# A change to a kernel

A Trainium2 kernel in raw Bass. Each change is traced through the code before it is run; then its result is given, and at the end why.

## The inputs

From the reference program:

~~~python
D_MODEL = 1024
BATCH = 1
SEQ = 128
DEPTH = 2
DEC_BATCH = 1
DEC_SEQ = 256
PAST_LEN = 128
GRID_W = 64
HEAD_DIM = 64
NA_HEADS = 4
NA_WIDTH = NA_HEADS * HEAD_DIM
NA_WIN_ROWS = 8
NA_WIN_COLS = 16
NA_QBLK_COLS = 16
NA_KBLK_COLS = NA_QBLK_COLS + NA_WIN_COLS
SC_WIDTH = 256
DA_HEADS = 4
DA_DIM = 64
DA_QK_WIDTH = 2 * DA_HEADS * DA_DIM
DA_V_WIDTH = DA_HEADS * 2 * DA_DIM
MIX_WIDTH = NA_WIDTH + SC_WIDTH + DA_V_WIDTH
IN_WIDTH = 3 * NA_WIDTH + 3 * SC_WIDTH + 2 * DA_QK_WIDTH + DA_V_WIDTH
IN_SPLITS = (NA_WIDTH, 2 * NA_WIDTH, 3 * NA_WIDTH,
             3 * NA_WIDTH + SC_WIDTH, 3 * NA_WIDTH + 2 * SC_WIDTH, 3 * NA_WIDTH + 3 * SC_WIDTH,
             3 * NA_WIDTH + 3 * SC_WIDTH + DA_QK_WIDTH, 3 * NA_WIDTH + 3 * SC_WIDTH + 2 * DA_QK_WIDTH)
QBLK = 128
ROPE_BASE = 10000.0
N_EXPERTS = 16
N_EXPERT_GROUPS = 4
EXPERTS_PER_GROUP = N_EXPERTS // N_EXPERT_GROUPS
TOP_K = 2
D_EXPERT = 256
DEEPNORM_ALPHA = (2 * DEPTH) ** 0.25
LN_EPS = 1e-5
def setup_inputs(seed: int = 0) -> dict:
    key = jax.random.key(seed)
    def nrm(i, shape, std):
        return jax.random.normal(jax.random.fold_in(key, i), shape, jnp.float32) * std
    D = D_MODEL
    return {
        "x_prompt": nrm(0, (BATCH, SEQ, D), 1.0),
        "x_sample": nrm(1, (DEC_BATCH, DEC_SEQ, D), 1.0),
        "cache_na_k": nrm(2, (DEC_BATCH, DEPTH, PAST_LEN, NA_HEADS, HEAD_DIM), 1.0),
        "cache_na_v": nrm(3, (DEC_BATCH, DEPTH, PAST_LEN, NA_HEADS, HEAD_DIM), 1.0),
        "cache_da_k": nrm(4, (DEC_BATCH, DEPTH, PAST_LEN, 2 * DA_HEADS, DA_DIM), 1.0),
        "cache_da_v": nrm(5, (DEC_BATCH, DEPTH, PAST_LEN, DA_HEADS, 2 * DA_DIM), 1.0),
        "c": nrm(6, (DEC_BATCH, D), 1.0),
        "c_ctx": nrm(7, (D,), 1.0),
        "w_mod": nrm(8, (DEPTH, D, 6 * D), 0.5 * D ** -0.5),
        "b_mod": nrm(9, (DEPTH, 6 * D), 0.02),
        "w_in": nrm(10, (DEPTH, D, IN_WIDTH), D ** -0.5),
        "na_rel_bias": nrm(11, (DEPTH, NA_HEADS, 2 * NA_WIN_ROWS - 1, 2 * NA_WIN_COLS - 1), 0.1),
        "sc_conv_w": nrm(12, (DEPTH, 3, SC_WIDTH), 3 ** -0.5),
        "sc_conv_b": nrm(13, (DEPTH, SC_WIDTH), 0.02),
        "da_lambda": nrm(14, (DEPTH, 4, DA_DIM), 0.1),
        "da_norm_g": 1.0 + nrm(15, (DEPTH, 2 * DA_DIM), 0.02),
        "w_out": nrm(16, (DEPTH, MIX_WIDTH, D), DEEPNORM_BETA * MIX_WIDTH ** -0.5),
        "ln1_g": 1.0 + nrm(17, (DEPTH, D), 0.02),
        "ln1_b": nrm(18, (DEPTH, D), 0.02),
        "w_router": nrm(19, (D, N_EXPERTS), D ** -0.5),
        "b_router": nrm(20, (N_EXPERTS,), 0.01),
        "moe_w1": nrm(21, (DEPTH, N_EXPERTS, D, D_EXPERT), D ** -0.5),
        "moe_w3": nrm(22, (DEPTH, N_EXPERTS, D, D_EXPERT), D ** -0.5),
        "moe_w2": nrm(23, (DEPTH, N_EXPERTS, D_EXPERT, D), DEEPNORM_BETA * D_EXPERT ** -0.5),
        "ln2_g": 1.0 + nrm(24, (DEPTH, D), 0.02),
        "ln2_b": nrm(25, (DEPTH, D), 0.02),
    }
def setup_inputs(seed=0):
    import zlib
    import numpy as np
    out = dict(_drawn_inputs(seed))
    spreads = {}
    factors = {'cache_na_k': 7.546,
     'cache_na_v': 6.631,
     'na_rel_bias': 64.0,
     'sc_conv_b': 30.94,
     'da_lambda': 4.216,
     'da_norm_g': 28.77,
     'b_router': 2.704}
    for name, (base, spread) in spreads.items():
        noise = np.random.default_rng([zlib.crc32(name.encode()), seed]).standard_normal(out[name].shape)
        drawn = base * np.exp(spread * noise) if base else spread * noise
        out[name] = __import__('jax').numpy.asarray(drawn.astype(out[name].dtype))
    for name, factor in factors.items():
        out[name] = (out[name] * factor).astype(out[name].dtype)
    return out
~~~

## The kernel

This version passes the check below. Parts that the changes do not touch are left out, as marked.

~~~python
from contextlib import ExitStack
import numpy as np
import concourse.bass as bass
from concourse import mybir
ALU = mybir.AluOpType
ACT = mybir.ActivationFunctionType
AX = mybir.AxisListType
F32 = mybir.dt.float32
BF16 = mybir.dt.bfloat16
U32 = mybir.dt.uint32
P = 128
D = 1024
KC = D // P
DEPTH = 2
TILES = 3
T = TILES * P
LAT = 2 * P
GRID_W = 64
DA_HEADS = 4
NA_HEADS = 4
DH = 64
E = 16
# ... lines 23 to 29 left out
SCALE = DH ** -0.5
# ... lines 31 to 39 left out
COLS = BLOCKS + 1
# ... lines 41 to 44 left out
VALUES = 3
# ... lines 46 to 54 left out
SLOT_BANK = {"A": 0, "B": 2, "C": 4, "D": 6, "E": 7}
STEPS = [("da", h, t) for h in range(DA_HEADS) for t in range(TILES)] + \
        [("na", h, t) for h in range(NA_HEADS) for t in range(TILES)]
N_STEPS = len(STEPS)
MIX_DELAY = 4
# ... lines 60 to 68 stand in the diff
            order.append(("rope", n - 1))
    return order
def projected(n):
    return (n % VALUES, n // VALUES) if n < KEY0 else (VALUES + (n - KEY0) // 2, (n - KEY0) % 2)
# ... lines 73 to 78 stand in the diff
    jobs += [(("score", 0), "A"), (("score", 1), "B")]
    mixes = 0
    for i, (kind, h, t) in enumerate(STEPS):
        if i + 2 < N_STEPS:
            jobs.append((("score", i + 2), "ABC"[(i + 2) % 3]))
        jobs.append((("probT", i), "D"))
        if i > 0:
            last, g, u = STEPS[i - 1]
            if u == 0:
                jobs.append((("out", last, g), "E"))
            if last == "da" and u == 2:
                jobs.append((("mod", 2 + g), "D"))
        if mixes < DA_HEADS and i == 3 * mixes + 2 + MIX_DELAY:
            jobs.append((("mixT", mixes), "D"))
# ... lines 93 to 99 stand in the diff
    for name, slot in jobs:
        assert name not in plan, name
        plan[name] = (slot, turn[slot])
        turn[slot] += 1
    return plan, turn
def hybrid_step_kernel(nc, walls, experts_in, x_in, cond_in, cache_in, bias_in, conv_in, lam_in, lamc_in, gain_in,
                       ln_in, router_in, brouter_in, bmod_in, bmod1_in, const_in,
                       y_prompt, y_sample, new_na_k, new_na_v, new_da_k, new_da_v):
    plan, turns = psum_plan()
# ... lines 109 to 111 left out
    with ExitStack() as ctx:
        def sb(name, shape, dt=F32):
            return ctx.enter_context(nc.sbuf_tensor(name, shape, dt))
        def sem(name):
            return ctx.enter_context(nc.semaphore(name))
# ... lines 117 to 127 left out
        bias = attn[:, 0:1536].rearrange("p (h s c) -> p h s c", h=NA_HEADS, s=6)
        probs = attn[:, 1536:3840].rearrange("p (b m k) -> p b m k", b=3, m=2)
        probT = attn[:, 3840:4608].rearrange("p (b k t) -> p b k t", b=2, k=3)
        mod2_b = attn[:, 0:4096].rearrange("p (c v d) -> p c v d", c=2, v=2)
        gate_b = sb("gate_b", [P, 2, D])
        ln_b = sb("ln_b", [P, 2, D])
        wide = sb("wide", [P, 1280])
        mrow = sb("mrow", [P, 4, 256])
        bmod1 = sb("bmod1", [P, DEPTH, 2, KC])
        modT = sb("modT", [P, 2, 2, KC])
# ... lines 138 to 160 left out
        stats = sb("stats", [P, 6, 2, 6])
        mv = sb("mv", [P, 6, 2])
        lnv = sb("lnv", [P, 6, 3])
        half = sb("half", [P, 4])
# ... lines 165 to 177 left out
        psum = ctx.enter_context(nc.psum_tensor("psum", [P, 8, 512], F32))
# ... lines 179 to 183 left out
        xn = act_a
        h2 = shared[:, 0:3072].rearrange("p (t d) -> p t d", t=TILES)
        mix = tail[:, 0:TILES * D].rearrange("p (c t) -> p c t", c=8)
        hT = act_b.rearrange("p (k t) -> p k t", k=KC)
# ... lines 188 to 198 left out
        full = {s: sem(f"full_{s}") for s in SLOT_BANK}
        free = {s: sem(f"free_{s}") for s in SLOT_BANK}
# ... lines 201 to 204 left out
        ln_in_s = sem("ln_in")
# ... lines 206 to 219 stand in the diff
        max_ready, prob_ready, av_done = sem("max_ready"), sem("prob_ready"), sem("av_done")
        ms_ready, rms_ready, on_ready, mix_sc = sem("ms_ready"), sem("rms_ready"), sem("on_ready"), sem("mix_sc")
        y_half = sem("y_half")
        h2_ready, h2_stored = sem("h2_ready"), sem("h2_stored")
# ... lines 224 to 239 left out
        def bank(name, n=1):
            b = SLOT_BANK[plan[name][0]]
            return psum[:, b:b + n, :] if n > 1 else psum[:, b, :]
        def claim(eng, L, name):
            slot, turn = plan[name]
            eng.wait_ge(free[slot], L * turns[slot] + turn + 1)
        def produced(ins, name):
            ins.then_inc(full[plan[name][0]], 1)
        def await_product(eng, L, name):
            slot, turn = plan[name]
            eng.wait_ge(full[slot], L * turns[slot] + turn + 1)
        def read_out(ins, name):
            ins.then_inc(free[plan[name][0]], 1)
        def await_read(eng, L, name):
            slot, turn = plan[name]
            eng.wait_ge(free[slot], L * turns[slot] + turn + 2)
        def before_last(L):
            return L.with_bounds(min_val=0, max_val=DEPTH - 2)
        def chain(eng, done):
            at = [0]
            def restart():
                at[0] = 0
                eng.sem_clear(done)
            def link(ins):
                at[0] += 1
                ins.then_inc(done, 1)
# ... lines 266 to 272 stand in the diff
        psD_a, psD_g = (psD.rearrange("p (j v f) -> p j v f", j=2, v=2)[:, :, v, :] for v in range(2))
        passed = {e: sem(f"passed_{e}") for e in ("sp", "pe", "act", "pool")}
        def stop_here(eng, name):
            eng.sem_inc(passed[name], 1)
        block = ctx.enter_context(nc.Block())
        @block.sync
        def _(sp):
# ... lines 280 to 283 left out
            sp.dma_start(bmod1[:, :, :, :], bmod1_in).then_inc(const_in_s, 16)
# ... lines 285 to 290 left out
            with sp.Fori(0, DEPTH) as L:
# ... lines 292 to 326 left out
                for r in range(2, E):
# ... lines 328 to 339 left out
                    with sp.Else():
                        if r >= BUFS:
                            sp.wait_ge(down_full, used)
                        sp.sem_inc(up_in[q], 16)
                        sp.sem_inc(down_in[q], 16)
        @block.tensor
        def _(pe):
# ... lines 347 to 354 left out
            def mod_vector(L, v):
                claim(pe, L, ("mod", v))
                column_groups(bank(("mod", v))[:, 0:256], range(4), lambda g: item(L, MODS0 + 4 * (v - 2) + g))
                pe.drain().then_inc(full[plan[("mod", v)][0]], 1)
# ... lines 359 to 371 left out
            def first_mods_T(layer):
                pe.wait_ge(mod1_rows, layer + 1)
                for v in range(2):
                    for c in range(2):
                        ins = pe.transpose(ps_mod1T[:, v, c, :], mrow1[:, v, c * P:(c + 1) * P], ident)
                ins.then_inc(mod1T_full, 1)
# ... lines 378 to 380 left out
            def project(L, n, w):
# ... lines 382 to 385 left out
                if n < KEY0 and n % VALUES == 0:
                    await_read(pe, L, ("hT", part))
# ... lines 388 to 400 left out
            def rope(L, c):
                await_read(pe, L, ("proj", KEY0 + c))
                claim(pe, L, ("rope", c))
                src = kT[:, c, :] if c < 4 else qT[:, c - 4, :]
                ins = pe.matmul(bank(("rope", c))[:, 0:LAT], swap, src[:, P:P + LAT], start=True, stop=True)
                produced(ins, ("rope", c))
            def score(L, i):
                kind, h, t = STEPS[i]
# ... lines 409 to 431 left out
            def prob_transposes(L, i):
                kind, h, t = STEPS[i]
# ... lines 434 to 436 left out
            def attend(L, i):
                kind, h, t = STEPS[i]
# ... lines 439 to 598 left out
            for s in SLOT_BANK:
                pe.sem_inc(free[s], 1)
            for s in (moe_done, up_full, hidT_full, down_full):
                pe.sem_inc(s, 1)
            pe.sem_inc(xT_full, 2)
# ... lines 604 to 607 left out
            with pe.Fori(0, DEPTH) as L:
                w = {}
                for kind, n in projection_order():
                    if kind == "hT":
                        pe.wait_ge(pre_xn, 3 * L + n + 1)
                        claim(pe, L, (kind, n))
# ... lines 614 to 620 stand in the diff
                transposes("cacheT", 6, lambda c: cache[:, c * P:(c + 1) * P])
                for n in range(KEY0 + 9, KEY0 + 12):
                    await_read(pe, L, ("proj", n))
                claim(pe, L, "kout")
# ... lines 625 to 628 left out
                for i, (kind, h, t) in enumerate(STEPS):
# ... lines 630 to 636 left out
                    if mixes < DA_HEADS and i == 3 * mixes + 2 + MIX_DELAY:
                        pe.wait_ge(on_ready, 4 * L + mixes + 1)
                        claim(pe, L, ("mixT", mixes))
                        transposes(("mixT", mixes), 3, lambda k: on[:, k, :])
                        mixes += 1
                attend(L, N_STEPS - 1)
# ... lines 643 to 663 stand in the diff
                place = bank("place")
                for t in range(TILES):
                    for s in range(t + 1):
                        pe.matmul(place[:, t * E:(t + 1) * E], ones if s < t else utri, maskb[:, s * E:(s + 1) * E],
                                  start=(s == 0), stop=(s == t), skip_group_check=True)
                for t in range(TILES):
# ... lines 670 to 675 stand in the diff
                    ins = pe.matmul(bank("index")[:, 0:2 * COLS], sel[:, n, :],
                                    where[:, n, :, :].rearrange("p a b -> p (a b)"),
                                    start=(n == 0), stop=(n == 2 * TILES - 1))
                produced(ins, "index")
# ... lines 680 to 690 left out
        def _(act):
            restart, link = chain(act, act_done)
            copy = ACT.Copy
            def pre_normalise(layer, t):
# ... lines 695 to 714 stand in the diff
                piece, piece_half = PIECES[item]
                await_product(act, L, name)
                if piece in V_COL:
                    col = V_COL[piece] + 256 * piece_half
                    ins = act.activation(v_sb[:, part, col:col + 256], bank(name)[:, 0:256], copy)
                elif piece in KCH:
                    ins = act.activation(kT[:, KCH[piece] + 2 * piece_half + part, 0:T], bank(name)[:, 0:T], copy)
                else:
                    ins = act.activation(qT[:, QCH[piece] + 2 * piece_half + part, :], bank(name)[:, 0:T], copy,
                                         scale=SCALE if piece in ("daq", "naq") else 1.0)
# ... lines 725 to 727 left out
            act.activation(conds[:, 0, :, :], condv[:, :, :], ACT.Exp, scale=-1.0).then_inc(cond_exp, 1)
            for s in (xT_ready, up_exp, hidT_ready):
                act.sem_inc(s, 1)
            act.sem_inc(yo_ready, 2)
            act.sem_inc(yo_stored, 64)
# ... lines 733 to 746 stand in the diff
                act.activation(lams[:, 2:4], lams[:, 0:2], ACT.Exp).then_inc(lam_exp, 1)
                await_product(act, L, "cacheT")
                read_out(act.activation(kT[:, :, 384:512], bank("cacheT", 2).rearrange("p a b -> p (a b)")[:, 0:768]
                                        .rearrange("p (c t) -> p c t", c=6), copy), "cacheT")
                await_product(act, L, "kout")
# ... lines 752 to 757 left out
                def exps(i):
                    kind, h, t = STEPS[i]
                    nk = P if t == 0 else 384
                    act.wait_ge(max_ready, N_STEPS * L + i + 1)
                    if i >= 3:
                        await_product(act, L, ("probT", i - 3))
                    n = 2 if kind == "da" else 1
                    for m in range(n):
                        src = bank(("score", i), 2)[:, m, 0:nk]
# ... lines 767 to 769 left out
                def probT_out(i):
                    kind, h, t = STEPS[i]
                    n = 1 if t == 0 else 3
                    name = ("probT", i)
                    await_product(act, L, name)
# ... lines 775 to 778 left out
                def head_out(i):
                    kind, h, t = STEPS[i]
                    name = ("out", kind, h)
                    await_product(act, L, name)
# ... lines 783 to 794 left out
                def mod_store(h):
                    act.wait_ge(mrow_ready, 4 * L + h + 1)
                    for c in range(2):
                        act.dma_start(mod_d[c, h, :].rearrange("(g n) -> g n", g=4),
                                      mrow[c:c + 97:32, h, :]).then_inc(mod_stored, 16)
                exps(0)
                mixes = 0
                for i in range(N_STEPS):
# ... lines 803 to 809 left out
                    if mixes < DA_HEADS and i == 3 * mixes + 2 + MIX_DELAY:
                        name = ("mixT", mixes)
                        await_product(act, L, name)
# ... lines 813 to 815 left out
                def h2T_out(t):
                    name = ("h2T", t)
                    await_product(act, L, name)
                    read_out(act.activation(hT[:, :, t * P:(t + 1) * P],
                                            bank(name, 2).rearrange("p a (b q) -> p (a b) q", q=P), copy), name)
                    act.wait_ge(h2_ready, 3 * L + t + 1)
                    act.dma_start(h2_d[t * P:(t + 1) * P, :], h2[:, t, :]).then_inc(h2_stored, 16)
                def logit_exps(t):
# ... lines 824 to 840 stand in the diff
                h2T_out(2)
# ... lines 842 to 852 left out
                def up_exps(i, half_block):
                    def exps_of(to, a):
                        act.wait_ge(up_full, i + 1)
                        act.wait_ge(hid_ready, i)
                        act.activation(to, a, ACT.Exp, scale=-1.0).then_inc(up_exp, 1)
# ... lines 858 to 870 left out
                def block_out(after, j, half_block):
                    def stored(n, pieces):
# ... lines 873 to 876 left out
                        for rows, columns, piece in pieces:
                            act.dma_start(moe_d[bass.ds(j * P, rows), columns:columns + 512], piece).then_inc(yo_stored, 16)
# ... lines 879 to 899 left out
                act.wait_ge(gates_ready, L + 1)
# ... lines 901 to 915 stand in the diff
            act.wait_ge(x_out, 48)
            act.wait_ge(state_out, 64 * DEPTH + 16)
        @block.vector
        def _(dve):
            restart, link = chain(dve, dve_done)
            tt, ts, stt = dve.tensor_tensor, dve.tensor_scalar, dve.scalar_tensor_tensor
            def norm_stats(L, n, src):
                for half_n in range(2):
# ... lines 924 to 940 stand in the diff
            link(dve.memset(tab[:, T_NONE:T_NONE + 1], 0.0))
            dve.sem_inc(hid_ready, 1)
            dve.sem_inc(gained, 1)
            dve.sem_inc(silu_step, 3)
            link(dve.memset(condT[:, :, :], 0.0))
            link(dve.memset(half[:, 0:3], -0.5))
            dve.memset(half[:, 3:4], EPS).then_inc(cond_ready, 1)
            dve.wait_ge(cond_in_s, 16)
            dve.wait_ge(cond_exp, 1)
            link(ts(conds[:, 1, :, :], conds[:, 0, :, :], 1.0, None, ALU.add))
            link(dve.reciprocal(conds[:, 0, :, :], conds[:, 1, :, :]))
# ... lines 952 to 958 stand in the diff
            def first_mods_out(layer, b):
                dve.wait_ge(mod1T_full, layer + 1)
                for c in range(2):
                    for v in range(2):
                        ins = tt(modT[:, c, v, :].rearrange("p (g h) -> p g h", h=2),
                                 ps_mod1T[:, v, :, c::32].rearrange("p h g -> p g h"),
                                 b[:, v, :].rearrange("p (g h) -> p g h", h=2), ALU.add)
                ins.then_inc(mod1_biased, 1)
                dve.wait_ge(mod1_biased, layer + 1)
                ts(modT[:, :, 1, :], modT[:, :, 1, :], 1.0, None, ALU.add).then_inc(mod1_ready, 1)
            first_mods_rows(0)
            dve.wait_ge(const_in_s, 32)
# ... lines 971 to 977 stand in the diff
            dve.tensor_copy(constb[:, 2 * P:3 * P], wide[:, P:2 * P]).then_inc(constb_ready, 1)
# ... lines 979 to 995 stand in the diff
                    dve.tensor_reduce(lams[:, a:a + 1], wide[:, 64 * a:64 * a + 64], AX.X, ALU.add).then_inc(lam_dot, 1)
                dve.wait_ge(lam_dot, 2 * L + 2)
                for c in range(8):
                    name = ("rope", c)
                    await_product(dve, L, name)
                    src = (kT[:, c, :] if c < 4 else qT[:, c - 4, :])[:, P:P + LAT]
# ... lines 1002 to 1004 left out
                    tt(src, src, wide[:, 0:LAT], ALU.add).then_inc(roped, 1)
# ... lines 1006 to 1010 left out
                def row_max(i):
                    kind, h, t = STEPS[i]
                    nk = P if t == 0 else 384
                    name = ("score", i)
                    await_product(dve, L, name)
# ... lines 1016 to 1026 left out
                def probabilities(i):
                    kind, h, t = STEPS[i]
# ... lines 1029 to 1032 left out
                    if kind == "da":
# ... lines 1034 to 1036 left out
                        stt(p[:, 0, :], p[:, 0, :], r[:, 0:1], p[:, 1, :], ALU.mult, ALU.subtract).then_inc(prob_ready, 1)
                    else:
                        link(dve.reciprocal(r[:, 0:1], rsum[:, i % 3, 0:1]))
                        ts(p[:, 0, :], p[:, 0, :], r[:, 0:1], None, ALU.mult).then_inc(prob_ready, 1)
                def head_scale(h):
                    dve.wait_ge(rms_ready, 4 * L + h + 1)
                    if h:
                        await_product(dve, L, ("mixT", h - 1))
# ... lines 1045 to 1047 left out
                    dve.sem_inc(on_ready, 1)
                def conv(c):
# ... lines 1050 to 1056 left out
                    dve.sem_inc(mix_sc, 1)
# ... lines 1058 to 1068 left out
                        head_scale(i // 3 - 1)
                def residual(t, tmp):
# ... lines 1071 to 1079 stand in the diff
                    await_product(dve, L, name)
                    ins = tt(wide[:, 0:D], bank(name, 2).rearrange("p a b -> p (a b)"), gate_b[:, min(t, 1), :], ALU.mult)
                    read_out(ins, name)
# ... lines 1083 to 1085 left out
                def last_residual(half_n):
# ... lines 1087 to 1089 left out
                    else:
                        await_product(dve, L, name)
# ... lines 1092 to 1095 left out
                    else:
                        read_out(ins, name)
                        await_read(dve, L, name)
                    link(stt(x[:, t, c], x[:, t, c], ALPHA, wide[:, c], ALU.mult, ALU.add))
                    link(dve.bn_stats(stats[:, (3 + 2 * t) % 3, half_n, :], x[:, t, c]))
                    if half_n == 1:
# ... lines 1102 to 1114 stand in the diff
                dve.wait_ge(mod2_in, 16 * (L + 1))
                modulate(0)
                first_residual(1)
                last_residual(0)
                first_gain(1)
# ... lines 1120 to 1129 stand in the diff
                    return rt[:, n, :].rearrange("p (g j) -> p g j", j=4)
                def ranks(val, n_out, a, b):
# ... lines 1132 to 1142 left out
                for t in range(TILES):
                    await_read(dve, L, ("logit", t))
# ... lines 1145 to 1149 left out
                link(ts(v16(4), v16(4), 2.0, None, ALU.is_lt))
# ... lines 1151 to 1153 left out
                link(ts(rt[:, 7, 0:TILES * GROUPS], rt[:, 7, 0:TILES * GROUPS], 1.0, None, ALU.is_lt))
# ... lines 1155 to 1160 stand in the diff
                link(tt(v16(9).rearrange("p (t e) -> p t e", t=TILES), v16(9).rearrange("p (t e) -> p t e", t=TILES),
                        st[:, 3:6].rearrange("p (t u) -> p t u", u=1).broadcast_to([P, TILES, E]), ALU.mult))
                await_product(dve, L, "place")
                tokens = rt[:, 2, 0:E]
                read_out(dve.tensor_copy(rt[:, :, :].rearrange("p n e -> p (n e)")[:, TILES * E:(2 * TILES + 1) * E],
# ... lines 1166 to 1190 left out
                dve.sem_inc(who_ready, 1)
# ... lines 1192 to 1228 left out
                dve.sem_inc(sel_ready, 1)
# ... lines 1230 to 1239 left out
                dve.sem_inc(table_ready, 1)
                await_product(dve, L, "index")
                src = bank("index")[:, 0:2 * COLS]
# ... lines 1243 to 1249 left out
                dve.sem_inc(kind_ready, 1)
# ... lines 1251 to 1254 left out
                dve.sem_inc(gates_ready, 1)
                first = dve.value_load(tabu[0:1, T_FIRST:T_FIRST + 1], min_val=1, max_val=BLOCKS * DEPTH + 1)
                count = dve.value_load(tabu[0:1, T_COUNT:T_COUNT + 1], min_val=1, max_val=BLOCKS)
                with dve.Fori(0, count) as j:
                    i = j + first
                    half_block = dve.value_load(is_half[0:1, bass.ds(j, 1)], min_val=0, max_val=1)
                    def gated(to, gate, a, g):
                        dve.wait_ge(up_exp, i + 1)
                        ts(gate, gate, 1.0, None, ALU.add).then_inc(silu_step, 1)
# ... lines 1264 to 1269 left out
                        tt(to, gate, g, ALU.mult).then_inc(hid_ready, 1)
# ... lines 1271 to 1274 left out
                def combine(t):
                    a, b = fetched[2 * t], fetched[2 * t + 1]
                    dve.wait_ge(first_gated, 3 * L + t + 1)
                    dve.wait_ge(pick_in[2 * t + 1], 16 * (L + 1))
                    link(stt(a, b, gates[:, 1, t:t + 1], a, ALU.mult, ALU.add))
                    link(tt(a, a, gate_b[:, min(t, 1), :], ALU.mult))
                    residual(t, a)
# ... lines 1282 to 1296 stand in the diff
            def rstd(L, n):
# ... lines 1298 to 1310 stand in the diff
                pool.dma_start(lamv[:, :, :], lam_in[l].partition_broadcast(P)).then_inc(layer_in_s, 16)
                pool.dma_start(lamc[:, :], lamc_in[l].partition_broadcast(P)).then_inc(layer_in_s, 16)
                pool.dma_start(gain[:, :], gain_in[l].partition_broadcast(P)).then_inc(layer_in_s, 16)
                for g in range(4):
                    pool.dma_start(mrow[32 * g:32 * g + 32, :, :], bmod_in[l, g].partition_broadcast(32)).then_inc(bmod_in_s, 16)
# ... lines 1316 to 1320 left out
            pool.dma_start(bias[:, :, :, :], bias_in[0]).then_inc(layer_bias_in, 16)
            pool.sem_inc(gcol_ready, 1)
            with pool.Fori(0, DEPTH) as L:
                restart()
                pool.wait_ge(gained, 6 * L + 1)
                stop_here(pool, "pool")
                pool.dma_start(ln_b[:, :, :], ln_in[L, 0:2].partition_broadcast(P)).then_inc(ln_in_s, 16)
# ... lines 1328 to 1331 left out
                with pool.If(L < 1):
                    pool.wait_ge(ln_in_s, 16)
                    pool.wait_ge(roped, 8)
                    for q in range(3):
                        pool.dma_start(moe_d.rearrange("(b p) d -> p b d", p=P)[:, BLOCKS // 3 * q:BLOCKS // 3 * (q + 1), :],
                                       ln_b[:, 0:1, :].broadcast_to([P, BLOCKS // 3, D])).then_inc(filled, 16)
                    pool.wait_ge(filled, 48)
                for h in range(DA_HEADS):
# ... lines 1340 to 1342 left out
                    pool.tensor_tensor(msr[:, 2, :], msr[:, 1, :], half[:, 0:3], ALU.pow).then_inc(rms_ready, 1)
# ... lines 1344 to 1348 left out
                pool.dma_start(mod2_b[:, :, :, :], mod_d[:, 1:3, :].partition_broadcast(P)).then_inc(mod2_in, 16)
                for n in range(3, 9):
                    rstd(L, n)
                pool.wait_ge(h2_ready, 3 * L + 3)
                stop_here(pool, "pool")
                pool.dma_start(ln_b[:, :, :], ln_in[L, 2:4].partition_broadcast(P)).then_inc(ln_in_s, 16)
                pool.dma_start(gate_b[:, :, :], mod_d[:, 3, :].partition_broadcast(P)).then_inc(gate2_in, 16)
                pool.wait_ge(h2_stored, 16 * 3 * (L + 1))
                await_read(pool, L, "index")
# ... lines 1358 to 1361 left out
                with pool.Fori(0, count + 1) as j:
                    g = j + first + L
                    def gather(b):
                        pool.tensor_copy(gcol[b][:, :], gidx[:, bass.ds(j, 1)]).then_inc(gcol_ready, 1)
                        pool.wait_ge(gcol_ready, g + 1)
                        stop_here(pool, "pool")
                        pool.indirect_dma_start(xg[b], None, h2_d[:, :],
                                                bass.IndirectOffsetOnAxis(gcol[b][:, 0:1], 0)).then_inc(xg_in[b], 16)
# ... lines 1370 to 1381 left out
                for t in range(TILES):
                    for a in range(2):
# ... lines 1384 to 1399 stand in the diff
                    pool.dma_start(bias[:, :, :, :], bias_in[before_last(L) + 1]).then_inc(layer_bias_in, 16)
# ... lines 1401 to 1444 left out
        for n, (piece, half) in enumerate(PIECES):
# ... lines 1446 to 1467 left out
    ins = {
        "weights": _weights(a(w_mod), a(w_in), a(w_out)),
        "experts": _experts(a(moe_w1), a(moe_w3), a(moe_w2)),
        "x": np.concatenate([a(x_prompt)[0], a(x_sample)[0]]).reshape(TILES, P, D),
        "cond": np.stack([a(c_ctx), a(c)[0]]).reshape(2, P, KC).transpose(1, 0, 2),
        "cache": cache,
# ... lines 1474 to 1485 left out
    ins = {k: np.ascontiguousarray(v) for k, v in ins.items()}
# ... lines 1487 to 1496 left out
~~~

## The check

Each version is built for the chip and then run in the instruction-level simulator with its race detector on. The run must end, and the outputs must be finite and agree with the reference within bounds. A version can fail by a data race, a semaphore race, a deadlock, NaN or inf, wrong values, a read of memory that it has not written, or a refusal by the build. The simulator fills memory that was never written with NaN and refuses most reads of bytes that still belong to an earlier tile.

## Change 1, to the kernel above

~~~diff
--- before.py
+++ after.py
@@ -60,9 +60,13 @@
 def projection_order():
     order = []
     for n in range(KEY0):
-        if n < TILES:
-            order.append(("hT", n))
+        if n == 0:
+            order.append(("hT", 0))
         order.append(("proj", n))
+        if n % VALUES == 0 and n // VALUES < TILES - 1:
+            order.append(("xn", n // VALUES + 1))
+        if n % VALUES == 1 and n // VALUES < TILES - 1:
+            order.append(("hT", n // VALUES + 1))
     for n in range(2 * (len(PIECES) - VALUES)):
         order.append(("proj", KEY0 + n))
         if 0 < n <= ROPES:
@@ -73,6 +77,8 @@
 def psum_plan():
     jobs, at = [], 0
     for name in projection_order():
+        if name[0] == "xn":
+            continue
         jobs.append((name, "DE"[name[1] % 2] if name[0] == "rope" else "BCA"[at % 3]))
         at += name[0] != "rope"
     jobs += [("cacheT", "C"), ("kout", "B")]
@@ -93,7 +99,7 @@
             mixes += 1
     jobs += [(("y", t), "ABC"[t]) for t in range(TILES)]
     for t in range(TILES):
-        jobs += [(("h2T", t), "ABC"[t]), (("logit", t), "DED"[t])]
+        jobs += [(("h2T", t), "ABC"[t]), (("logit", t), "E")]
     jobs.append(("place", "E"))
     jobs.append(("index", "D"))
     turn, plan = {s: 0 for s in SLOT_BANK}, {}
@@ -206,14 +212,14 @@
         cond_exp, cond_ready = sem("cond_exp"), sem("cond_ready")
         constb_ready = sem("constb_ready")
         lam_dot, lam_exp = sem("lam_dot"), sem("lam_exp")
-        stats_ready, rstd_ready, xn_ready = sem("stats_ready"), sem("rstd_ready"), sem("xn_ready")
+        stats_ready, rstd_ready = sem("stats_ready"), sem("rstd_ready")
+        pre_half, pre_full, pre_root, pre_rooted = (sem(f"pre_{n}") for n in ("half", "full", "root", "rooted"))
         pre_mv, pre_rstd, pre_xn = sem("pre_mv"), sem("pre_rstd"), sem("pre_xn")
         gained = sem("gained")
         mrow_ready, mod_stored = sem("mrow_ready"), sem("mod_stored")
         mod1_full, mod1_rows, mod1T_full, mod1_biased, mod1_ready = (
             sem(n) for n in ("mod1_full", "mod1_rows", "mod1T_full", "mod1_biased", "mod1_ready"))
         gate1_in, mod2_in, gate2_in = sem("gate1_in"), sem("mod2_in"), sem("gate2_in")
-        hT_second = sem("hT_second")
         roped = sem("roped")
         kout_ready, state_out = sem("kout_ready"), sem("state_out")
         bias_ready = sem("bias_ready")
@@ -266,7 +272,7 @@
                 eng.wait_ge(done, at[0])
             return restart, link
         ps_mod1 = psum[:, 6, :].rearrange("p (v n) -> p v n", v=2)
-        ps_mod1T = psum[:, 7, :].rearrange("p (v c r) -> p v c r", v=2, c=2)
+        ps_mod1T = psum[:, 6, :].rearrange("p (v c r) -> p v c r", v=2, c=2)
         hid2, silu2 = (v.rearrange("p (j f) -> p j f", j=2) for v in (hid, silu))
         psA, psB, psC, psD = (psum[:, 0:2, :].rearrange("p a b -> p (a b)"), psum[:, 2, :],
                               psum[:, 4:6, :].rearrange("p a b -> p (a b)"), psum[:, 6, :])
@@ -614,7 +620,7 @@
                         transposes((kind, n), KC, lambda k: xn[:, n, :].rearrange("p (a k) -> p a k", k=KC)[:, :, k])
                     elif kind == "rope":
                         rope(L, n)
-                    else:
+                    elif kind == "proj":
                         project(L, n, w)
                 pe.wait_ge(layer_in_s, (L + 1) * 16 * 5)
                 claim(pe, L, "cacheT")
@@ -643,21 +649,17 @@
                 for t in range(TILES):
                     out_proj(L, t)
                 with pe.If(L < DEPTH - 1):
-                    claim(pe, L, ("logit", 0))
+                    claim(pe, L, "index")
                     first_mods(lambda j: item(L, NEXT0 + j), (range(4),))
                 router_T(L, 0)
                 router_T(L, 1)
-                with pe.If(L < DEPTH - 1):
-                    claim(pe, L, ("logit", 1))
-                    first_mods_T(L + 1)
                 pe.wait_ge(router_in_s, 48)
                 router(L, 0)
-                with pe.If(L < DEPTH - 1):
-                    pe.wait_ge(mod1_ready, L + 2)
-                    stop_here(pe, "pe")
                 router(L, 1)
                 router_T(L, 2)
                 router(L, 2)
+                with pe.If(L < DEPTH - 1):
+                    first_mods_T(L + 1)
                 pe.wait_ge(constb_ready, 3)
                 pe.wait_ge(mask_ready, L + 1)
                 claim(pe, L, "place")
@@ -670,6 +672,9 @@
                     ins = pe.matmul(place[:, TILES * E:TILES * E + E], ones, maskb[:, t * E:(t + 1) * E],
                                     start=(t == 0), stop=(t == TILES - 1), skip_group_check=True)
                 produced(ins, "place")
+                with pe.If(L < DEPTH - 1):
+                    pe.wait_ge(mod1_ready, L + 2)
+                    stop_here(pe, "pe")
                 pe.wait_ge(sel_ready, L + 1)
                 claim(pe, L, "index")
                 for n in range(2 * TILES):
@@ -695,20 +700,16 @@
                 act.wait_ge(pre_rstd, 3 * layer + t + 1)
                 act.activation(xn[:, t, :], x[:, t, :], ACT.Identity, scale=lnv[:, 3 + t, 1:2],
                                bias=lnv[:, 3 + t, 2:3]).then_inc(pre_xn, 1)
-            def normalise(L, n, src, dst):
-                act.wait_ge(rstd_ready, 9 * L + n - 2)
-                act.activation(dst, src, ACT.Identity, scale=lnv[:, n % 3, 1:2],
-                               bias=lnv[:, n % 3, 2:3]).then_inc(xn_ready, 1)
-            def modulated(t, first_k):
+            def modulated(t):
                 src, c = bank(("hT", t), 2).rearrange("p a b -> p (a b)"), min(t, 1)
-                for k in range(first_k, KC):
+                for k in range(KC):
                     ins = act.activation(hT[:, k, t * P:(t + 1) * P], src[:, k * P:(k + 1) * P],
                                          ACT.Identity, scale=modT[:, c, 1, k:k + 1], bias=modT[:, c, 0, k:k + 1])
                 return ins
             def modulate_first(layer):
                 act.wait_ge(mod1_ready, layer + 1)
                 await_product(act, layer, ("hT", 0))
-                read_out(modulated(0, 0), ("hT", 0))
+                read_out(modulated(0), ("hT", 0))
             def project_out(L, n):
                 name = ("proj", n)
                 item, part = projected(n)
@@ -733,14 +734,14 @@
             act.sem_inc(state_out, 16)
             pre_normalise(0, 0)
             modulate_first(0)
-            pre_normalise(0, 1)
-            pre_normalise(0, 2)
             with act.Fori(0, DEPTH) as L:
                 restart()
                 for kind, n in projection_order():
                     if kind == "hT" and n > 0:
                         await_product(act, L, (kind, n))
-                        modulated(n, KC // 2).then_inc(hT_second, 1)
+                        read_out(modulated(n), (kind, n))
+                    elif kind == "xn":
+                        pre_normalise(L, n)
                     elif kind == "proj":
                         project_out(L, n)
                 act.wait_ge(lam_dot, 2 * L + 2)
@@ -824,17 +825,7 @@
                     name = ("logit", t)
                     await_product(act, L, name)
                     read_out(act.activation(rt[:, 0, t * E:(t + 1) * E], bank(name)[:, 0:E], ACT.Exp, scale=-1.0), name)
-                def post_norm(t):
-                    normalise(L, 3 + 2 * t, x[:, t, :], x[:, t, :])
-                def pre_norm(t):
-                    normalise(L, 4 + 2 * t, x[:, t, :], h2[:, t, :])
-                post_norm(0)
-                pre_norm(0)
-                post_norm(1)
-                pre_norm(1)
-                post_norm(2)
                 h2T_out(0)
-                pre_norm(2)
                 h2T_out(1)
                 logit_exps(0)
                 logit_exps(1)
@@ -901,15 +892,9 @@
                 for t in range(TILES):
                     act.wait_ge(pick_in[2 * t], 16 * (L + 1))
                     act.activation(fetched[2 * t], fetched[2 * t], copy, scale=gates[:, 0, t:t + 1]).then_inc(first_gated, 1)
-                normalise(L, 9, x[:, 0, :], x[:, 0, :])
-                normalise(L, 10, x[:, 1, :], x[:, 1, :])
                 with act.If(L < DEPTH - 1):
                     pre_normalise(L + 1, 0)
                     modulate_first(L + 1)
-                normalise(L, 11, x[:, 2, :], x[:, 2, :])
-                with act.If(L < DEPTH - 1):
-                    for t in (1, 2):
-                        pre_normalise(L + 1, t)
             for t in range(TILES):
                 act.wait_ge(gained, 6 * (DEPTH - 1) + 3 + t + 2)
                 act.dma_start(y_prompt if t == 0 else y_sample[(t - 1) * P:t * P, :], x[:, t, :]).then_inc(x_out, 16)
@@ -924,17 +909,22 @@
                     ins = dve.bn_stats(stats[:, n % 3, half_n, :], src[:, 512 * half_n:512 * half_n + 512])
                     link(ins)
                 dve.bn_aggr(mv[:, n % 3, :], stats[:, n % 3, :, :].rearrange("p a b -> p (a b)")).then_inc(stats_ready, 1)
-            def pre_stats(t):
+            def pre_stats(t, layer):
                 for half_n in range(2):
-                    ins = dve.bn_stats(stats[:, 3 + t, half_n, :], x[:, t, 512 * half_n:512 * half_n + 512])
-                    link(ins)
+                    dve.bn_stats(stats[:, 3 + t, half_n, :], x[:, t, 512 * half_n:512 * half_n + 512])\
+                        .then_inc(pre_half, 1)
+                dve.wait_ge(pre_half, 6 * layer + 2 * t + 2)
+                dve.sem_inc(pre_full, 1)
                 dve.bn_aggr(mv[:, 3 + t, :], stats[:, 3 + t, :, :].rearrange("p a b -> p (a b)")).then_inc(pre_mv, 1)
             def mod_out(L, v):
                 name = ("mod", v)
                 if v == 2:
                     dve.wait_ge(bmod_in_s, 64 * (L + 1))
                 await_product(dve, L, name)
-                link(tt(mrow[:, v - 2, :], bank(name)[:, 0:256], mrow[:, v - 2, :], ALU.add))
+                if v == 4:
+                    link(stt(mrow[:, v - 2, :], bank(name)[:, 0:256], 1.0, mrow[:, v - 2, :], ALU.add, ALU.add))
+                else:
+                    link(tt(mrow[:, v - 2, :], bank(name)[:, 0:256], mrow[:, v - 2, :], ALU.add))
                 dve.sem_inc(free[plan[name][0]], 1)
                 dve.sem_inc(mrow_ready, 1)
             link(dve.memset(tab[:, :], 1.0))
@@ -952,7 +942,7 @@
             tt(condT[:, :, 0:2], condv[:, :, :].rearrange("p c k -> p k c"),
                conds[:, 0, :, :].rearrange("p c k -> p k c"), ALU.mult).then_inc(cond_ready, 1)
             dve.wait_ge(x_in_s[0], 16)
-            pre_stats(0)
+            pre_stats(0, 0)
             def first_mods_rows(layer):
                 dve.wait_ge(mod1_full, layer + 1)
                 dve.tensor_copy(mrow1[:, :, :], ps_mod1).then_inc(mod1_rows, 1)
@@ -971,7 +961,7 @@
             first_mods_out(0, bmod1[:, 0, :, :])
             for t in (1, 2):
                 dve.wait_ge(x_in_s[t], 16)
-                pre_stats(t)
+                pre_stats(t, 0)
             dve.wait_ge(router_in_s, 48)
             dve.tensor_copy(constb[:, 0:P], wide[:, 0:P]).then_inc(constb_ready, 1)
             dve.memset(constb[:, P:2 * P], 1.0).then_inc(constb_ready, 1)
@@ -979,17 +969,6 @@
             dve.wait_ge(constb_ready, 3)
             with dve.Fori(0, DEPTH) as L:
                 restart()
-                dve.wait_ge(mod1_ready, L + 1)
-                for t in (1, 2):
-                    name = ("hT", t)
-                    await_product(dve, L, name)
-                    c = min(t, 1)
-                    for k in range(KC // 2):
-                        ins = ts(hT[:, k, t * P:(t + 1) * P], bank(name, 2).rearrange("p a b -> p (a b)")[:, k * P:(k + 1) * P],
-                                 modT[:, c, 1, k:k + 1], modT[:, c, 0, k:k + 1], ALU.mult, ALU.add)
-                    link(ins)
-                    dve.wait_ge(hT_second, 2 * L + t)
-                    dve.sem_inc(free[plan[name][0]], 1)
                 dve.wait_ge(layer_in_s, (L + 1) * 16 * 5)
                 link(tt(wide[:, 0:128].rearrange("p (a b) -> p a b", a=2), lamv[:, 0:3:2, :], lamv[:, 1:4:2, :], ALU.mult))
                 for a in range(2):
@@ -1071,9 +1050,15 @@
                     ins = stt(x[:, t, :], x[:, t, :], ALPHA, tmp, ALU.mult, ALU.add)
                     link(ins)
                 dve.wait_ge(gate1_in, 16 * (L + 1))
-                def gain_bias(t):
-                    link(tt(x[:, t, :], x[:, t, :], ln_b[:, 0, :], ALU.mult))
-                    link(tt(x[:, t, :], x[:, t, :], ln_b[:, 1, :], ALU.add))
+                def centred(t, n, to, by):
+                    dve.wait_ge(stats_ready, 9 * L + n - 2)
+                    link(stt(to, x[:, t, :], mv[:, n % 3, 0:1], by, ALU.subtract, ALU.mult))
+                def scaled(L, n, to, plus):
+                    dve.wait_ge(rstd_ready, 9 * L + n - 2)
+                    return stt(to, to, lnv[:, n % 3, 1:2], plus, ALU.mult, ALU.add)
+                def gain_bias(t, n):
+                    centred(t, n, x[:, t, :], ln_b[:, 0, :])
+                    link(scaled(L, n, x[:, t, :], ln_b[:, 1, :]))
                     dve.sem_inc(gained, 1)
                 def first_residual(t):
                     name = ("y", t)
@@ -1102,13 +1087,11 @@
                         dve.bn_aggr(mv[:, (3 + 2 * t) % 3, :], stats[:, (3 + 2 * t) % 3, :, :].rearrange("p a b -> p (a b)"))\
                             .then_inc(stats_ready, 1)
                 def first_gain(t):
-                    dve.wait_ge(xn_ready, 9 * L + 1 + 2 * t)
-                    gain_bias(t)
+                    gain_bias(t, 3 + 2 * t)
                     norm_stats(L, 4 + 2 * t, x[:, t, :])
                 def modulate(t):
-                    dve.wait_ge(xn_ready, 9 * L + 2 + 2 * t)
-                    link(stt(h2[:, t, :], mod2_b[:, min(t, 1), 1, :], 1.0, h2[:, t, :], ALU.add, ALU.mult))
-                    tt(h2[:, t, :], h2[:, t, :], mod2_b[:, min(t, 1), 0, :], ALU.add).then_inc(h2_ready, 1)
+                    centred(t, 4 + 2 * t, h2[:, t, :], mod2_b[:, min(t, 1), 1, :])
+                    scaled(L, 4 + 2 * t, h2[:, t, :], mod2_b[:, min(t, 1), 0, :]).then_inc(h2_ready, 1)
                 dve.wait_ge(ln_in_s, (2 * L + 1) * 16)
                 first_residual(0)
                 first_gain(0)
@@ -1120,10 +1103,9 @@
                 last_residual(1)
                 modulate(1)
                 first_gain(2)
+                modulate(2)
                 with dve.If(L < DEPTH - 1):
                     first_mods_rows(L + 1)
-                    first_mods_out(L + 1, bmod1[:, bass.ds(before_last(L) + 1, 1), :, :].rearrange("p u v k -> p (u v) k"))
-                modulate(2)
                 def v16(n):
                     return rt[:, n, :]
                 def v44(n):
@@ -1155,6 +1137,8 @@
                 link(tt(v44(8), v44(4), rt[:, 7, 0:TILES * GROUPS].rearrange("p (g u) -> p g u", u=1)
                         .broadcast_to([P, TILES * GROUPS, 4]), ALU.mult))
                 dve.tensor_copy(maskb[:, :], v16(8)).then_inc(mask_ready, 1)
+                with dve.If(L < DEPTH - 1):
+                    first_mods_out(L + 1, bmod1[:, bass.ds(before_last(L) + 1, 1), :, :].rearrange("p u v k -> p (u v) k"))
                 link(tt(v16(9), v16(8), v16(2), ALU.mult))
                 link(dve.tensor_reduce(st[:, 0:3], v16(9).rearrange("p (t e) -> p t e", t=TILES), AX.X, ALU.add))
                 link(dve.reciprocal(st[:, 3:6], st[:, 0:3]))
@@ -1282,15 +1266,11 @@
                     norm_stats(L, 9 + t, x[:, t, :])
                 dve.wait_ge(gate2_in, 16 * (L + 1))
                 dve.wait_ge(ln_in_s, (2 * L + 2) * 16)
-                combine(0)
-                combine(1)
-                dve.wait_ge(gained, 6 * L + 5)
-                pre_stats(0)
-                combine(2)
-                for t in (1, 2):
-                    dve.wait_ge(xn_ready, 9 * L + 7 + t)
-                    gain_bias(t)
-                    pre_stats(t)
+                for t in range(TILES):
+                    combine(t)
+                    gain_bias(t, 9 + t)
+                    with dve.If(L < DEPTH - 1):
+                        pre_stats(t, L + 1)
         @block.gpsimd
         def _(pool):
             restart, link = chain(pool, pool_done)
@@ -1298,13 +1278,18 @@
                 pool.wait_ge(stats_ready, 9 * L + n - 2)
                 reciprocal_root(n % 3, rstd_ready)
             def pre_rstd_of(layer, t):
-                pool.wait_ge(pre_mv, 3 * layer + t + 1)
-                reciprocal_root(3 + t, pre_rstd)
+                b, n = 3 + t, 3 * layer + t
+                pool.wait_ge(pre_mv, n + 1)
+                pool.tensor_tensor(lnv[:, b, 0:1], mv[:, b, 1:2], half[:, 3:4], ALU.add).then_inc(pre_root, 1)
+                pool.wait_ge(pre_root, 2 * n + 1)
+                pool.tensor_tensor(lnv[:, b, 1:2], lnv[:, b, 0:1], half[:, 0:1], ALU.pow).then_inc(pre_root, 1)
+                pool.wait_ge(pre_root, 2 * n + 2)
+                pool.sem_inc(pre_rooted, 1)
+                pool.tensor_scalar(lnv[:, b, 2:3], mv[:, b, 0:1], lnv[:, b, 1:2], -1.0, ALU.mult, ALU.mult)\
+                    .then_inc(pre_rstd, 1)
             def reciprocal_root(b, done):
                 link(pool.tensor_tensor(lnv[:, b, 0:1], mv[:, b, 1:2], half[:, 3:4], ALU.add))
-                link(pool.tensor_tensor(lnv[:, b, 1:2], lnv[:, b, 0:1], half[:, 0:1], ALU.pow))
-                pool.tensor_scalar(lnv[:, b, 2:3], mv[:, b, 0:1], lnv[:, b, 1:2], -1.0, ALU.mult, ALU.mult)\
-                    .then_inc(done, 1)
+                pool.tensor_tensor(lnv[:, b, 1:2], lnv[:, b, 0:1], half[:, 0:1], ALU.pow).then_inc(done, 1)
             def layer_loads(l):
                 pool.dma_start(cache[:, :], cache_in[l]).then_inc(layer_in_s, 16)
                 pool.dma_start(convp[:, :, :], conv_in[l]).then_inc(layer_in_s, 16)
@@ -1384,16 +1369,10 @@
                         pool.indirect_dma_start(fetched[2 * t + a], None, moe_d[:, :],
                                                 bass.IndirectOffsetOnAxis(ridx[:, a, t:t + 1], 0))\
                             .then_inc(pick_in[2 * t + a], 16)
-                pool.wait_ge(ln_in_s, (2 * L + 2) * 16)
-                rstd(L, 9)
-                pool.wait_ge(xn_ready, 9 * L + 7)
-                link(pool.tensor_tensor(x[:, 0, :], x[:, 0, :], ln_b[:, 0, :], ALU.mult))
-                pool.tensor_tensor(x[:, 0, :], x[:, 0, :], ln_b[:, 1, :], ALU.add).then_inc(gained, 1)
-                rstd(L, 10)
-                pre_rstd_of(L + 1, 0)
-                rstd(L, 11)
-                for t in (1, 2):
-                    pre_rstd_of(L + 1, t)
+                for t in range(TILES):
+                    rstd(L, 9 + t)
+                    with pool.If(L < DEPTH - 1):
+                        pre_rstd_of(L + 1, t)
                 with pool.If(L < DEPTH - 1):
                     pool.wait_ge(moe_done, L + 2)
                     stop_here(pool, "pool")
~~~

### Trace

1. Hunks in order.
- `projection_order`: hT(1) and hT(2) move between projections; new `"xn"` entries; `psum_plan` skips them.
- Logits: slots "DED" become "E" (bank 7).
- Semaphores: `xn_ready`, `hT_second` go; `pre_half`, `pre_full`, `pre_root`, `pre_rooted` come.
- `ps_mod1T`: bank 7 to bank 6.
- PE: `kind == "proj"` test; first mods claim "index" (D); `first_mods_T` after `router(L, 2)`; the `mod1_ready` wait moves after "place".
- ACT: `normalise` removed; `modulated` does all 8 chunks; `pre_normalise` of tiles 1, 2 enters the loop.
- DVE: `pre_stats` loses `link`; `mod_out` adds 1.0 at v=4; hT half removed; `centred`/`scaled` replace ACT's normalisation; `first_mods_out` after `maskb`; a new tail loop.
- Pool: `pre_rstd_of` on its own semaphores, `reciprocal_root` shortened, tail gain removed.

2. Projection order. VALUES is 3, and three token parts give KEY0 = 9. The list becomes hT0, p0, xn1, p1, hT1, p2, p3, xn2, p4, hT2, p5, p6 and on. Slots from "BCA": hT0 B, p0 C, p1 A, hT1 B, p2 C, p3 A, p4 B, hT2 C, p5 A. The total of jobs is unchanged, so later slots keep their phase. Part 1 starts at p3 and part 2 at p6, both behind `await_read(pe, L, ("hT", part))`, and each hT precedes its part.

3. Can PE and ACT deadlock there? PE at hT1 waits `pre_xn` >= 3L+2. ACT supplies it at xn1, after reading p0, which PE has produced. hT1 claims B, freed by hT0's read, which ACT does before the loop trip. hT2 claims C after p2's read; ACT reads p2, p3, does xn2, reads p4, and PE issued all three first. `pre_xn` for hT2 is 3L+3, the xn2 increment. No cycle forms.

4. hT release. The DVE `sem_inc(free...)` is replaced by ACT's `read_out(modulated(n), (kind, n))`, one increment per hT. The eight ACT writes precede the incrementing one in ACT's queue, which the Trainium skill's PSUM page calls strict FIFO. Is `modT` ready without DVE's removed wait? `modulate_first(layer)` waits `mod1_ready` >= layer+1 earlier on the same engine.

5. Does xn living longer collide with other data? Of the projection outputs, ACT writes only `v_sb` parts during p0 to p4, and p0's output could already land before hT2 in the previous order. Aliases of `act_a` are left out, but no new buffer kind is written inside the extended interval: qT and kT begin at n=9, after hT2.

6. Bank 6 for both mods views. 2x2x128 fp32 is 512 columns, one bank. In the loop PE claims "index", the last D turn, so every probT, mod and mixT of the layer has been read. `first_mods` writes; DVE copies in `first_mods_rows` and increments `mod1_rows`; `first_mods_T` waits `mod1_rows` >= L+2 before overwriting the bank; DVE reads after `mod1T_full`. "index" matmuls come behind PE's `mod1_ready` >= L+2, whose instruction follows `mod1_biased`, after every read of the bank. With the If not taken, the bank is not touched.
Before the loop, rope 0 writes bank 6 only after p0's wait on hT0's read, and ACT made that read after `mod1_ready`. Closed.

7. Cycle among routers? PE: h2T0, h2T1, logit 0, logit 1, h2T2, logit 2, `first_mods_T`, mask wait. Logit 1 needs logit 0 read; ACT does h2T_out(0), (1), logits 0, 1, then h2T_out(2), so it gets there. DVE performs `first_mods_rows` right after `modulate(2)`, depending only on `mod1_full`, which PE issued before the routers. DVE then makes `maskb`, and only after it waits `mod1T_full`, which PE issued before waiting `mask_ready`. PE produces "place" and then waits `mod1_ready`; DVE reaches that before reading "place". No cycle. Place on E claims after logit 2's read, by plan order.

8. Arithmetic of the norms. `stt(to, x, mean, by, subtract, mult)` gives (x-mean)*by, and `scaled` gives that times rstd plus `plus`; the operand order agrees with the kept `stt(..., ALPHA, tmp, mult, add)`. For h2, `by` must be 1+scale. `mod2_b` comes from `mod_d[:, 1:3]`, so index 1 there is mrow row 2, which is v=4, and `mod_out` adds 1.0 exactly at v==4. Its operands are one PSUM tensor, an immediate and one SBUF tensor, within the PSUM page's limit of one PSUM tensor input. The bias rows are added once.

9. Counts. `stats_ready` and `rstd_ready` step n=3..11 as 9L+1..9L+9. DVE sequence of stats: 3, 4, 5, 6, 7, 8, then 9, 10, 11. Slot reuse n%3: 7 overwrites slot 1 after `modulate(0)` has waited rstd 4; 6 follows gain 3; 8 follows gain 5; 9 follows `modulate(1)` (6); 10 follows gain 7; 11 follows `modulate(2)` (8). Pool's mv read precedes its `rstd_ready` increment, and DVE waited that before overwriting.

10. Suspicion: `scaled` in `modulate(0)` increments only `h2_ready`; can pool's rstd(7) overwrite lnv slot 1 under that read? Pool waits `stats_ready` >= 9L+5, raised by a later DVE bn_aggr. DVE is strict FIFO, with linked instructions in between, so the read is finished. The same holds for slots 0 and 2. The in-place second pass follows `link` in `centred`, so the read-after-write on x and h2 is waited for, as the VectorE page demands.

11. Links under If. A `link` in a skipped branch would leave `dve_done` short. `pre_stats(t, L + 1)` sits under If but uses `pre_half`: 6*layer+2t+2 is 2, 4, 6 for layer 0 and 8, 10, 12 for layer 1, two increments each. `pre_rstd_of` uses `pre_root` 2n+1, 2n+2 with n=3*layer+t: 1, 2 first, 11, 12 last. `first_mods_out` contains no link. Pool's `rstd(L, 9 + t)`, which links, is outside the If.

12. Tail. DVE combine(t), stats, wait rstd 9+t, gain, pre_stats; pool rstd(9+t), then `pre_mv` >= 3(L+1)+t+1. Each alternates with the other, so no cycle. `gained` starts at 1 and gains six per layer: pool's 6L+1 is 7 at L=1, and ACT's last store wait 6+3+t+2 is 11, 12, 13, matching tile t's gain.

13. Removed waits. Pool no longer reads `ln_b`, so its `ln_in_s` wait may go; DVE retains (2L+1)*16 and (2L+2)*16. The reload of `ln_b` 2:4 waits `h2_ready` 3L+3, raised by `modulate(2)` after gain 2. The next layer's reload waits `gained` 6L+1. `mod2_b` reads stay behind `mod2_in`. h2's first DVE write follows y(0)'s product, as ACT's did through rstd 4.

14. DVE at layer start loses its hT waits and enters `lamv` work earlier. It waits `layer_in_s`, and writes `wide`, whose printed users in that span are DVE instructions; the rope sum awaits PE's product, itself behind ACT's kT and qT writes. Closed on the printed lines; other users are in omitted lines.

15. Weighing. No fault was met. The riskiest new access is the transposed mods in bank 6 beside the mods rows and "index"; `pe.wait_ge(mod1_rows, layer + 1)` and the moved `mod1_ready` wait close it. Remaining risk lies in aliases in omitted lines and in any leftover use of a removed name. The forecast is a pass.

Verdict before the run: it passes the check (chance of passing: 80 in 100).

### Result

The version passed the check. It also gave the right result on a Trainium2 chip.

## Why change 1 passed

A near version deadlocked:

~~~text
DeadlockException: Deadlock detected!
simulate(): machine quiescent with 12 timeline(s) still parked — deadlock:
  Core 0: DVE waits for an instruction of its own.
  The program has branches, so an instruction said to be still to come may never run.
  Core 0: DVE is stuck at I-9478 (TensorTensor, kernel.py:1261): dve_done (Sem119) is 195 and must be >= 197. DVE I-8592 (TensorTensor, kernel.py:970) adds 1 on each pass of its loop, and DVE is stuck in that loop at I-9478; 213 more instructions would add to it.
[cut]
~~~

From that version to this one (the hunks that bear on the fault; 3 others are left out):

~~~diff
--- before.py
+++ after.py
@@ -909,8 +910,10 @@
                     link(ins)
                 dve.bn_aggr(mv[:, n % 3, :], stats[:, n % 3, :, :].rearrange("p a b -> p (a b)")).then_inc(stats_ready, 1)
-            def pre_stats(t):
+            def pre_stats(t, layer):
                 for half_n in range(2):
-                    ins = dve.bn_stats(stats[:, 3 + t, half_n, :], x[:, t, 512 * half_n:512 * half_n + 512])
-                    link(ins)
+                    dve.bn_stats(stats[:, 3 + t, half_n, :], x[:, t, 512 * half_n:512 * half_n + 512])\
+                        .then_inc(pre_half, 1)
+                dve.wait_ge(pre_half, 6 * layer + 2 * t + 2)
+                dve.sem_inc(pre_full, 1)
                 dve.bn_aggr(mv[:, 3 + t, :], stats[:, 3 + t, :, :].rearrange("p a b -> p (a b)")).then_inc(pre_mv, 1)
             def mod_out(L, v):
@@ -1268,5 +1271,5 @@
                     gain_bias(t, 9 + t)
                     with dve.If(L < DEPTH - 1):
-                        pre_stats(t)
+                        pre_stats(t, L + 1)
         @block.gpsimd
         def _(pool):
@@ -1276,15 +1279,16 @@
                 reciprocal_root(n % 3, rstd_ready)
             def pre_rstd_of(layer, t):
-                pool.wait_ge(pre_mv, 3 * layer + t + 1)
-                reciprocal_root(3 + t, pre_rstd)
+                b, n = 3 + t, 3 * layer + t
+                pool.wait_ge(pre_mv, n + 1)
+                pool.tensor_tensor(lnv[:, b, 0:1], mv[:, b, 1:2], half[:, 3:4], ALU.add).then_inc(pre_root, 1)
+                pool.wait_ge(pre_root, 2 * n + 1)
+                pool.tensor_tensor(lnv[:, b, 1:2], lnv[:, b, 0:1], half[:, 0:1], ALU.pow).then_inc(pre_root, 1)
+                pool.wait_ge(pre_root, 2 * n + 2)
+                pool.sem_inc(pre_rooted, 1)
+                pool.tensor_scalar(lnv[:, b, 2:3], mv[:, b, 0:1], lnv[:, b, 1:2], -1.0, ALU.mult, ALU.mult)\
+                    .then_inc(pre_rstd, 1)
             def reciprocal_root(b, done):
                 link(pool.tensor_tensor(lnv[:, b, 0:1], mv[:, b, 1:2], half[:, 3:4], ALU.add))
-                root = pool.tensor_tensor(lnv[:, b, 1:2], lnv[:, b, 0:1], half[:, 0:1], ALU.pow)
-                if done is rstd_ready:
-                    root.then_inc(done, 1)
-                    return
-                link(root)
-                pool.tensor_scalar(lnv[:, b, 2:3], mv[:, b, 0:1], lnv[:, b, 1:2], -1.0, ALU.mult, ALU.mult)\
-                    .then_inc(done, 1)
+                pool.tensor_tensor(lnv[:, b, 1:2], lnv[:, b, 0:1], half[:, 0:1], ALU.pow).then_inc(done, 1)
             def layer_loads(l):
                 pool.dma_start(cache[:, :], cache_in[l]).then_inc(layer_in_s, 16)
~~~

The place most likely to break was a counted link inside a branch that the last layer skips. `link` adds 1 to `at[0]` while the program is built and waits for that total; `with dve.If(L < DEPTH - 1)` around `pre_stats` is skipped when L = 1. A `link` inside would raise the expected total without the increment.

The near version did this: `pre_stats(t)` linked two `bn_stats`. Its message says `dve_done` "is 195 and must be >= 197", a gap of two, which equals one skipped `pre_stats`. By the line numbers of the hunks, line 1261 is `link(tt(a, a, gate_b[:, min(t, 1), :], ALU.mult))` in `combine`. It is held by the wait of the linked `stt` before it, which at t = 1 is the first link after the skipped t = 0 branch; the message does not name the skipped pair.

This version counts on `pre_half`, from the layer number: `dve.wait_ge(pre_half, 6 * layer + 2 * t + 2)`. The wait stands in the same branch as its two increments, so skipping drops both. Pool had the same flaw in `reciprocal_root` with two links per `pre_rstd_of`; `pre_root` with 2n+1 and 2n+2 cures it. That half was not shown failing by the run. The deciding rule comes from the code of `chain`, and the message confirms it.

The trace in hindsight. The forecast was right; step 11 decided it. Its counts recompute: `pre_half` 2, 4, 6 then 8, 10, 12; `pre_root` ends at 11, 12.

Step 10 holds: between `scaled` in `modulate(0)` and the bn_aggr for n=7 come linked instructions, among them those of `gain_bias` and `norm_stats` in `first_gain(1)`.

Two details are false, and neither changes the outcome. Step 4 puts eight writes before the incrementing one; `modulated` returns the eighth, so seven precede it and the queue order still covers them. Step 13 says that Pool no longer reads `ln_b`; only its tail gain went, and the fill of `moe_d` under `pool.If(L < 1)` still reads it, behind its own `pool.wait_ge(ln_in_s, 16)`.

Steps 5 and 14 rested on left-out aliases and other users of `wide`; step 2 took KEY0 = 9 from omitted lines. The pass settles these in the simulator, and the chip result was right.

To carry over. When instructions move under a runtime branch, check that none of them advances a counter kept at build time, such as `link`'s `at[0]`; no wait that still runs may count an increment that the branch skips, unless an `Else` makes it up, as SP's does for `up_in`.
